# A change to a kernel

A Trainium2 kernel in raw Bass. Each change is traced through the code before it is run; then its result is given, and at the end why.

## The inputs

From the reference program:

~~~python
D_MODEL = 1024
BATCH = 1
SEQ = 256
DEPTH = 1
DEC_BATCH = 1
DEC_SEQ = 32
PAST_LEN = 128
CHUNK = 64
D_MIX = D_MODEL
HGRN_WIDTH = D_MIX // 2
HGRN_KDIM = 128
HGRN_HEADS = HGRN_WIDTH // HGRN_KDIM
HGRN_VDIM = HGRN_WIDTH // HGRN_HEADS
CONV_CH = D_MIX - HGRN_WIDTH
CONV_WIDTH = 31
IN_COLS = 4 * HGRN_WIDTH + 2 * CONV_CH
N_EXPERTS = 32
TOP_K = 4
D_FF = D_MODEL
SWIGLU_LIMIT = 7.0
SWIGLU_ALPHA = 1.702
PLE_DIM = 256
MOE_BLOCK = 128
EPS = 1e-6
kernel_name = 'hybrid_hgrn2_conformer_moe_stream_step'
_drawn_inputs = setup_inputs
def setup_inputs(seed: int = 0) -> dict:
    key = jax.random.key(seed)
    ks = jax.random.split(key, 32)
    f32 = jnp.float32
    def nrm(k, shape, scale):
        return jax.random.normal(k, shape, f32) * scale
    def gain(k, shape):
        return 1.0 + nrm(k, shape, 0.05)
    return {
        'x_prompt': nrm(ks[0], (BATCH, SEQ, D_MODEL), 1.0),
        'x_sample': nrm(ks[1], (DEC_BATCH, DEC_SEQ, D_MODEL), 1.0),
        'state_hgrn': nrm(ks[2], (DEPTH, DEC_BATCH, HGRN_HEADS, HGRN_KDIM, HGRN_VDIM), 0.5),
        'cache_conv': nrm(ks[3], (DEPTH, DEC_BATCH, CONV_WIDTH - 1, CONV_CH), 0.5),
        'p_prompt': nrm(ks[4], (DEPTH, BATCH, SEQ, PLE_DIM), 1.0),
        'p_sample': nrm(ks[5], (DEPTH, DEC_BATCH, DEC_SEQ, PLE_DIM), 1.0),
        'norm_mix': gain(ks[6], (DEPTH, D_MODEL)),
        'w_in': nrm(ks[7], (DEPTH, D_MODEL, IN_COLS), D_MODEL ** -0.5),
        'hgrn_lb_logits': nrm(ks[8], (DEPTH + 1, HGRN_WIDTH), 0.5),
        'hgrn_norm': gain(ks[9], (DEPTH, HGRN_WIDTH)),
        'conv_w': nrm(ks[10], (DEPTH, CONV_WIDTH, CONV_CH), CONV_WIDTH ** -0.5),
        'conv_b': nrm(ks[11], (DEPTH, CONV_CH), 0.01),
        'conv_ln_g': gain(ks[12], (DEPTH, CONV_CH)),
        'conv_ln_b': nrm(ks[13], (DEPTH, CONV_CH), 0.01),
        'w_out': nrm(ks[14], (DEPTH, D_MIX, D_MODEL), D_MIX ** -0.5),
        'norm_ffn': gain(ks[15], (DEPTH, D_MODEL)),
        'w_router': nrm(ks[16], (DEPTH, D_MODEL, N_EXPERTS), D_MODEL ** -0.5),
        'b_router': nrm(ks[17], (DEPTH, N_EXPERTS), 0.01),
        'w_gate_up': nrm(ks[18], (DEPTH, N_EXPERTS, D_MODEL, 2 * D_FF), D_MODEL ** -0.5),
        'b_gate_up': nrm(ks[19], (DEPTH, N_EXPERTS, 2 * D_FF), 0.01),
        'w_down': nrm(ks[20], (DEPTH, N_EXPERTS, D_FF, D_MODEL), D_FF ** -0.5),
        'b_down': nrm(ks[21], (DEPTH, N_EXPERTS, D_MODEL), 0.01),
        'w_ple': nrm(ks[22], (DEPTH, PLE_DIM, D_MODEL), PLE_DIM ** -0.5),
        'norm_ple': gain(ks[23], (DEPTH, D_MODEL)),
        'w_ple_gate': nrm(ks[24], (DEPTH, D_MODEL, D_MODEL), D_MODEL ** -0.5),
        'norm_final': gain(ks[25], (D_MODEL,)),
    }
def setup_inputs(seed=0):
    import zlib
    import numpy as np
    out = dict(_drawn_inputs(seed))
    spreads = {}
    factors = {'b_gate_up': 8.0, 'b_down': 8.0, 'norm_ple': 7.537}
    for name, (base, spread) in spreads.items():
        noise = np.random.default_rng([zlib.crc32(name.encode()), seed]).standard_normal(out[name].shape)
        drawn = base * np.exp(spread * noise) if base else spread * noise
        out[name] = __import__('jax').numpy.asarray(drawn.astype(out[name].dtype))
    for name, factor in factors.items():
        out[name] = (out[name] * factor).astype(out[name].dtype)
    return out
~~~

## The kernel

This version passes the check below. Parts that the changes do not touch are left out, as marked.

~~~python
from contextlib import ExitStack
import numpy as np
import concourse.bass as bass
from concourse import mybir
ALU = mybir.AluOpType
ACT = mybir.ActivationFunctionType
F32 = mybir.dt.float32
BF16 = mybir.dt.bfloat16
I32 = mybir.dt.int32
U32 = mybir.dt.uint32
AX = mybir.AxisListType.X
P = 128
D = 1024
DC = D // P
NB = 3
SEQ, DEC = 256, 32
T = SEQ + DEC
ROWS = [P, P, DEC]
H, KD = 4, 128
W = H * KD
CW = 31
PAD = CW - 1
UP = PAD + SEQ + PAD + DEC
CV = UP - PAD
# ... lines 25 to 35 left out
RING = 6
# ... lines 37 to 44 left out
C_ID, C_TRI, C_ONE, C_IOTA, C_MASK, C_EYE, C_OVER = 0, 128, 256, 384, 448, 640, 674
C_END = C_OVER + OVER * PAIRS
R_MIX, R_FFN, R_PLE, R_LB, R_CB, R_LG, R_LBI, R_HN, R_END = 0, 8, 16, 24, 32, 36, 40, 44, 48
R_XG = R_END + CW * H
# ... lines 49 to 65 left out
        self.engine, self.semaphore, self.count = engine, semaphore, 0
# ... lines 67 to 72 left out
def convolve(V, own, cc, w, U, out, par, done, ready):
    tap = par[:, R_END + w * H + cc:R_END + w * H + cc + 1]
    if w:
        own.engine.wait_ge(own.semaphore, done[cc])
    if w == 0:
        ins = V.tensor_scalar(out[:, cc, :], U[:, cc, 0:CV], tap, par[:, R_CB + cc:R_CB + cc + 1],
                              ALU.mult, ALU.add)
    elif w < CW - 1:
        ins = V.scalar_tensor_tensor(out=out[:, cc, :], in0=U[:, cc, w:w + CV], scalar=tap,
                                     in1=out[:, cc, :], op0=ALU.mult, op1=ALU.add)
    else:
        V.scalar_tensor_tensor(out=out[:, cc, 0:SEQ], in0=U[:, cc, w:w + SEQ], scalar=tap,
                               in1=out[:, cc, 0:SEQ], op0=ALU.mult, op1=ALU.add)
        ins = V.scalar_tensor_tensor(out=out[:, cc, SEQ:T], in0=U[:, cc, w + CV - DEC:w + CV],
                                     scalar=tap, in1=out[:, cc, CV - DEC:CV], op0=ALU.mult, op1=ALU.add)
    if w < CW - 1:
        done[cc] = own.inc(ins)
    else:
        ins.then_inc(ready, 1)
def program(nc, a, o):
    with ExitStack() as ctx:
# ... lines 94 to 97 left out
        ps = ctx.enter_context(nc.psum_tensor("ps", [P, 8, 512], F32))
        ring = sb("ring", RING * UNIT)
        cst = sb("cst", C_END)
        par = sb("par", R_XG + DC)
# ... lines 102 to 108 left out
        pT = sb("pT", 2 * T)
        def cs(at, n, rows=P):
            return cst[0:rows, at:at + n]
# ... lines 112 to 142 left out
        qf, kf, cf = ar(H * T), ar(H * T), ar(H * T)
        U_flat = ar(H * UP)
        U = blocks(U_flat, H)
        cacc = blocks(ar(H * CV), H)
# ... lines 147 to 150 left out
        So = ar(W)
# ... lines 152 to 154 left out
        mix_rows = cacc[0:DC, 2, 0:P]
        gain_rows = cacc[0:4, 1, 0:2 * P]
        crow = Kd[0:PAD, 0:W]
        A_Q = DC * T
        A_CONV = A_Q + 3 * H * T + H * UP
# ... lines 160 to 162 left out
        reset = KdT_flat[:, 0:H * T]
# ... lines 164 to 169 stand in the diff
        lq, lk = xs[:, 0:H * T], xs[:, H * T:2 * H * T]
        og = blocks(arena[:, A_Q:A_Q + NB * W])
        osq = blocks(arena[:, A_Q + NB * W:A_Q + 2 * NB * W])
        pr = blocks(xs[:, 2 * H * T:2 * H * T + NB * 256])
# ... lines 174 to 181 left out
        def h4(x):
            return blocks(x, H)
# ... lines 184 to 210 left out
        def pcol(at, n):
            return par[:, at:at + n]
# ... lines 213 to 222 stand in the diff
            "um_mm", "st_ready", "o_mm", "osq_ready", "gated", "hvar", "hsqrt", "mixa_ready", "mixa_mm", "mixa_copied",
# ... lines 224 to 231 stand in the diff
            "xt3_mm", "xt_ev", "gate_ready", "sig_ready", "up_ready", "gs_ready", "hid_ready", "hidt_mm",
# ... lines 233 to 235 left out
        full = [sem(f"ring_full{i}") for i in range(RING)]
# ... lines 237 to 242 left out
        gate0, gate1 = (place_of(PAIRS * PER + n).rearrange("p (c n) -> p c n", c=DC) for n in range(2))
# ... lines 244 to 257 stand in the diff
        @block.sync
        def _(sp):
            at_row = 0
            rows = par_rows[:, 0:P]
            for b in range(NB):
                src, r = ROW_OF[b]
                sp.dma_start(X2[0:ROWS[b], b, :], src[0, r:r + ROWS[b], :]).then_inc(S[f"x_in{b}"], 16)
                if b == 0:
                    sp.dma_start(cst[:, 0:C_TRI], a["consts"][:, 0:C_TRI]).then_inc(S["id_in"], 16)
            sp.dma_start(mix_rows, a["norm_mix"].rearrange("l (c p) -> (l c) p", p=P)).then_inc(S["mix_in"], 16)
            def w_in(u, lo, hi, done):
# ... lines 269 to 275 stand in the diff
                sp.dma_start(rows[at_row:at_row + n, :],
                             a[name].rearrange("l (c p) -> (l c) p", p=P)).then_inc(S["par_in"], 16)
                at_row += n
# ... lines 279 to 288 stand in the diff
                sp.wait_ge(S["proj_mm"], PROJ_DONE[u - RING])
                sp.dma_start(slot(u).rearrange("p (c n) -> p c n", c=DC),
                             a["w_out"][0, :, n * W:(n + 1) * W].rearrange("(c p) n -> p c n", p=P)
                             ).then_inc(full[u % RING], 16)
            sp.wait_ge(S["proj_mm"], PROJ_DONE[2])
            sp.dma_start(slot(8)[:, 0:2 * D].rearrange("p (c n) -> p c n", c=2),
                         a["w_ple"][0].rearrange("(c p) n -> p c n", p=P)).then_inc(full[8 % RING], 16)
# ... lines 296 to 320 left out
            sp.wait_ge(S["table_ready"], 1)
# ... lines 322 to 336 left out
            for b in GATE_ORDER:
                sp.wait_ge(S[f"y_ready{b}"], 2 if b == 1 else 1)
                dst = outs["yp"][0, b * P:(b + 1) * P, :] if b < 2 else outs["ys"][0]
                sp.dma_start(dst, sg[0:ROWS[b], b, :]).then_inc(S["out_done"], 16)
            sp.wait_ge(S["out_done"], 16 * 7)
        @block.tensor
        def _(pe):
# ... lines 344 to 350 stand in the diff
                for c in range(DC):
                    t = tr(ps[:, 2 + 2 * b + c // 4, (c % 4) * n:(c % 4 + 1) * n],
                           xn[0:n, b, c * P:(c + 1) * P], cs(C_ID, n, n))
                    if c % 4 == 3:
                        t.then_inc(S["xt_mm"], 1)
            def turn_params():
                pe.wait_ge(S["cst_in"], 16)
                pe.wait_ge(S["par_in"], 16 * 10)
                tr(ps[:, 1, DC:R_END + DC], par_rows[0:R_END, 0:P], cs(C_ID, R_END, R_END))
                tr(ps[:, 1, 64:64 + CW * H], par_rows[0:CW * H, P:2 * P],
# ... lines 361 to 382 stand in the diff
                return ROUND[t % 6]
# ... lines 384 to 394 stand in the diff
                    t.then_inc(S["proj_mm"], 1)
            def row_block(src, w, b, bank, ks, last, w_from=0):
                for k in ks:
                    if b < 2:
                        t = mm(ps[:, bank, :], src[:, k, b * P:(b + 1) * P], w[:, k - w_from, :],
# ... lines 400 to 406 left out
            def level(l):
                lqs, lks = (qf, kf) if l == 0 else (lq, lk)
                if l:
                    pe.wait_ge(S["lev_q"], l)
                    pe.wait_ge(S["lev_k"], l)
                else:
                    pe.wait_ge(S["kd_ready"], 1)
                    pe.wait_ge(S["q_ready"], 4)
                if l >= 2:
                    pe.wait_ge(S["lev_done"], l - 1)
                out = ps[:, 1 + l % 2, 0:NB * H * CH].rearrange("p (b h t) -> p b h t", b=NB, h=H)
                for i in range(NCH):
                    b, j = divmod(i, 4)
                    for h in range(H):
                        t = mm(out[j * CH:(j + 1) * CH, b, h, :], h4(lks)[:, h, i * CH:(i + 1) * CH],
                               h4(lqs)[:, h, i * CH:(i + 1) * CH], start=True, stop=True,
# ... lines 423 to 447 stand in the diff
            def turn_keys(b):
                if b == 2:
                    pe.wait_ge(S["kdt_ready"], 1)
                for h in range(H):
                    t = tr(ps[0:ROWS[b], 1 + b % 2, h * KD:(h + 1) * KD],
                           h4(Kd)[:, h, b * P:b * P + ROWS[b]], ident)
                t.then_inc(S["kdt_mm"], 1)
            pe.wait_ge(full[4], 16)
# ... lines 456 to 462 left out
            turn_keys(2)
# ... lines 464 to 470 stand in the diff
                    for i in chunks_of[b]:
# ... lines 472 to 510 left out
            def turn_outputs(b):
                n = ROWS[b]
                pe.wait_ge(S["mixa_ready"], b + 1)
                for c in range(4):
                    t = tr(ps[:, O_BANK[b], c * n:(c + 1) * n], og[0:n, b, c * P:(c + 1) * P], cs(C_ID, n, n))
                t.then_inc(S["mixa_mm"], 1)
# ... lines 517 to 523 left out
            pe.wait_ge(full[0], 32)
            pe.wait_ge(full[1], 32)
# ... lines 526 to 534 left out
            def out_first(b, halves=range(2)):
                if b == 0:
                    pe.wait_ge(S["st_ready"], NCH)
                pe.wait_ge(S["mixa_copied"], b + 1)
                if b == 2:
                    sample_rows(range(4))
# ... lines 541 to 580 stand in the diff
                    if c % 4 == 3:
                        t.then_inc(S["xt2_mm"], 1)
            def router(b):
                n = ROWS[b]
                pe.wait_ge(S["x2_lo"], b + 1)
                pe.wait_ge(S["x2_hi"], b + 1)
# ... lines 587 to 590 left out
            for b in range(2):
                pe.wait_ge(S["mixc_ready"], b + 1)
                for n in range(2):
                    row_block(mixT, wout[n], b, X_BANK[b][n], range(4, DC), DC - 1).then_inc(S["out_mm"], 1)
            turn_rows(0)
            pe.wait_ge(S["mixc_ready"], 3)
            sample_rows(range(4, DC)).then_inc(S["out_mm"], 1)
            turn_rows(1)
            pe.wait_ge(S["wr_ready"], 1)
            router(0)
# ... lines 601 to 606 stand in the diff
            for b2 in range(NB):
# ... lines 608 to 614 stand in the diff
                pe.wait_ge(S["sel_ready"], j + 1)
# ... lines 616 to 623 left out
            def turn_tokens(j):
                for n in range(2):
                    pe.wait_ge(S["gath_ev"], j * 2 + (n + 1))
                    for c in range(4 * n, 4 * n + 4):
                        lo = 256 * (c // 2) + c % 2
                        t = tr(ps[:, PP + n, (c % 4) * P:(c % 4 + 1) * P], gath[:, lo:lo + 255:2], ident)
                    t.then_inc(S["xt3_mm"], 1)
            pe.wait_ge(S["xs_l"], NB)
# ... lines 632 to 640 stand in the diff
                if b == 0:
# ... lines 642 to 737 left out
            def ending(steps):
                pe.wait_ge(S["gw_ev"], steps + 1)
                pe.wait_ge(S["y_ev"], steps * 2 + 2)
                def last_combine(b):
                    for n in range(2):
                        bank = LAST_BANK[2 * b + n]
# ... lines 744 to 785 left out
        def _(act):
            fn, copy = nc.scalar.activation, nc.scalar.copy
            def square(n, b, junk):
                if b or n:
                    act.wait_ge(S["sq"], NB * n + b)
                fn(junk, X2[:, b, :], ACT.Square, accum_out=ss[:, b:b + 1]).then_inc(S["sq"], 1)
            def root(n, b):
                act.wait_ge(S["nvar"], NB * n + b + 1)
                fn(rstd[:, b:b + 1], rstd[:, b:b + 1], ACT.Sqrt).then_inc(S["nsqrt"], 1)
            act.wait_ge(S["hss_ready"], 1)
            fn(hrs[:, 0:1], hss[:, 0:1], ACT.Sqrt)
            for b in range(NB):
                act.wait_ge(S[f"x_in{b}"], 16)
                if b == 2:
                    act.wait_ge(S["zero_ready"], 1)
                square(0, b, junk1)
# ... lines 802 to 817 stand in the diff
                for q in range(4):
                    ins = write(slice(0, DEC), slice(n * W + q * P, n * W + (q + 1) * P),
# ... lines 820 to 832 stand in the diff
            fn(Qd, cf, ACT.Exp).then_inc(S["ec_ready"], 1)
            act.wait_ge(S["ed_ready"], 1)
            fn(Kd, lev, ACT.Exp).then_inc(S["edx_ready"], 1)
# ... lines 836 to 851 stand in the diff
                         ).then_inc(S["v_ready"], 1)
            def keys(b):
                act.wait_ge(S["kdt_mm"], b + 1)
                if b == 0:
                    act.wait_ge(S["u_ready"], H)
                copy(KdT[0:ROWS[b], b, :], ps[0:ROWS[b], 1 + b % 2, :]).then_inc(S["kdt_ready"], 1)
# ... lines 858 to 863 left out
            def gate_sigmoid(b):
                act.wait_ge(S["proj_mm"], 19 + b + 1)
# ... lines 866 to 889 left out
            for s_ in range(2):
                copy(tails[:, s_ * W:(s_ + 1) * W], ps[0:PAD, 3 + s_, :]).then_inc(S["tail_ready"], 1)
# ... lines 892 to 896 left out
            act.dma_start(outs["ss"][0, 0].rearrange("h k v -> k h v"),
                          So.rearrange("p (h v) -> p h v", h=H)).then_inc(S["out_done"], 16)
            act.wait_ge(S["tail_ready"], 2)
            act.dma_start(outs["cp"][0, 0], tails[:, 0:W]).then_inc(S["out_done"], 16)
            act.dma_start(outs["cs"][0, 0], tails[:, W:2 * W]).then_inc(S["out_done"], 16)
            def per_layer(i):
                n, b = divmod(i, NB)
# ... lines 904 to 915 stand in the diff
            for b in range(NB):
                act.wait_ge(S["cx_ready"], b + 1)
                cols = slice(b * P, b * P + ROWS[b])
                for cc in range(H):
                    ins = fn(csq[:, cc, cols], cacc[:, cc, cols], ACT.Sigmoid, scale=pcol(R_LG + cc, 1),
# ... lines 921 to 927 stand in the diff
            def high(b):
                act.wait_ge(S["xn2_ready"], b + 1)
                n = ROWS[b]
                out = xsb[:, b, 0, :] if b < 2 else xssb[0:DEC, :]
                fn(out, X2[0:n, b, :], ACT.Copy, scale=rstd[0:n, b:b + 1]).then_inc(S["xs_h"], 1)
            def middle(b):
                act.wait_ge(*((S["xs_rh"], b + 1) if b < 2 else (S["xs_rh_s"], 1)))
                if b < 2:
                    copy(xsb[:, b, 1, :], xn2[:, b, :]).then_inc(S["xs_m"], 1)
                else:
                    copy(xssb[DEC:2 * DEC, :], xn2[DEC:2 * DEC, b, :]).then_inc(S["xs_m"], 1)
            def low(b):
                act.wait_ge(*((S["xs_rm"], b + 1) if b < 2 else (S["xs_rm_s"], 1)))
                if b < 2:
                    copy(xsb[:, b, 2, :], xn2[:, b, :]).then_inc(S["xs_l"], 1)
                else:
                    copy(xssb[2 * DEC:3 * DEC, :], xn2[2 * DEC:3 * DEC, b, :]).then_inc(S["xs_l"], 1)
            def tokens_hi(b):
                n = ROWS[b]
                act.wait_ge(S["xt2_mm"], 2 * b + 2)
                copy(hT[:, 4:8, b * P:b * P + n], ps[:, ((3, 4), (1, 2), (5, 6))[b][1], 0:4 * n].rearrange(
                    "p (c t) -> p c t", c=4)).then_inc(S["x2_hi"], 1)
# ... lines 950 to 968 left out
            low(1)
            act.wait_ge(S["top_ready"], 1)
# ... lines 971 to 985 stand in the diff
                copy_gathered(j + 1)
                for n in range(2):
                    act.wait_ge(S["gate_ready"], j * 2 + (n + 1))
                    fn(sgm, gbuf, ACT.Sigmoid, scale=ALPHA).then_inc(S["sig_ready"], 1)
# ... lines 990 to 992 left out
                for e in range(2):
# ... lines 994 to 996 left out
                    copy(ybuf[rows, 512:D], ps[64:P, 4 + e, :]).then_inc(S["y_ev"], 1)
            with act.Fori(0, PAIRS) as j:
                step(j)
            act.wait_ge(S["table_ready"], 1)
# ... lines 1001 to 1010 left out
            def gate_rows(b, n):
                act.wait_ge(S["pg_mm"], 2 * GATE_ORDER.index(b) + n + 1)
                bank = PG_BANK[2 * b + n]
# ... lines 1014 to 1050 left out
        def _(pool):
            own = Own(pool, S["pool"])
# ... lines 1053 to 1069 left out
        def _(dve):
            V = nc.vector
            own = Own(dve, S["dve"])
# ... lines 1073 to 1076 left out
            V.memset(hss, 0.0).then_inc(S["hss_ready"], 1)
            V.memset(eps_col, EPS).then_inc(S["hss_ready"], 1)
            zero_rest(X2[:, 2, :]).then_inc(S["zero_ready"], 1)
            V.memset(msk4[:, NB * E:4 * E], 0.0)
            def mean(n, b):
                dve.wait_ge(S["sq"], NB * n + b + 1)
                V.tensor_scalar(rstd[:, b:b + 1], ss[:, b:b + 1], 1.0 / D, EPS, ALU.mult, ALU.add
                                ).then_inc(S["nvar"], 1)
            def invert(n, b):
                dve.wait_ge(S["nsqrt"], NB * n + b + 1)
                link(V.reciprocal(rstd[:, b:b + 1], rstd[:, b:b + 1]))
            for b in range(NB):
                mean(0, b)
                if b:
                    invert(0, b - 1)
                    V.tensor_scalar(xn[:, b - 1, :], X2[:, b - 1, :], rstd[:, b - 1:b], None, ALU.mult
# ... lines 1093 to 1099 stand in the diff
                    t = ROWS[b]
                    dve.wait_ge(S[done], 2 * b + n + 1)
                    V.tensor_tensor(dst[:, 4 * n:4 * n + 4, b * P:b * P + t],
                                    ps[:, banks[2 * b + n], 0:4 * t].rearrange("p (c t) -> p c t", c=4),
# ... lines 1104 to 1110 stand in the diff
            link(V.tensor_tensor(lb_m, pcol(R_LB, H), pcol(R_LB + H, H), ALU.max))
            V.tensor_tensor(blocks(lb_e, 2), blocks(pcol(R_LB, 2 * H), 2),
                            lb_m.unsqueeze(1).broadcast_to([P, 2, H]), ALU.subtract).then_inc(S["lb_sub"], 1)
# ... lines 1114 to 1117 left out
            link(V.tensor_scalar(oml, lbt, -1.0, 1.0, ALU.mult, ALU.add))
# ... lines 1119 to 1131 stand in the diff
            by_chunk = cf.rearrange("p (i t) -> p i t", t=CH)
# ... lines 1133 to 1147 left out
            def level_q(l):
# ... lines 1149 to 1151 left out
                else:
                    dve.wait_ge(S["bias_ready"], 1)
                if l == 1:
                    V.tensor_tensor(lq, qf, lev, ALU.mult).then_inc(S["lev_q"], 1)
# ... lines 1156 to 1162 left out
            def masked(l):
# ... lines 1164 to 1178 left out
                V.tensor_tensor(score[0:DEC, 2], score[0:DEC, 2], stmp[0:DEC, 2], ALU.add
                                ).then_inc(S["lev_done"], 1)
# ... lines 1181 to 1224 stand in the diff
            product(3)
            taps(16)
# ... lines 1227 to 1241 left out
            def gate(b):
                bank = (0, 3, 4, 5, 6, 7)[(19 + b) % 6]
# ... lines 1244 to 1267 left out
            def outputs_gain(b):
                n = ROWS[b]
                dve.wait_ge(S["mixa_mm"], b + 1)
# ... lines 1271 to 1277 stand in the diff
            taps(3)
            gate(0)
            for i in range(4, 8):
                state(i)
                taps(2)
# ... lines 1283 to 1293 left out
            taps(2)
            gated(2)
            outputs_gain(1)
            taps(2)
# ... lines 1298 to 1304 stand in the diff
            dve.wait_ge(S["mean_mm"], 1)
# ... lines 1306 to 1310 left out
            dve.wait_ge(S["csqrt"], 1)
# ... lines 1312 to 1329 left out
            V.tensor_tensor(wrc, wrc, by_token(R_FFN, DC, E), ALU.mult).then_inc(S["wr_ready"], 1)
# ... lines 1331 to 1407 left out
            link(V.tensor_tensor(chosen, cs(C_IOTA, E).unsqueeze(1).unsqueeze(1).broadcast_to([P, NB, TOPK, E]),
                                 topf[:, :, 0:TOPK].unsqueeze(3).broadcast_to([P, NB, TOPK, E]), ALU.is_equal))
# ... lines 1410 to 1416 stand in the diff
            V.tensor_copy(posm[DEC:2 * DEC, 2, 0:E], posm[0:DEC, 2, 0:E])
            link(V.tensor_copy(posm[2 * DEC:3 * DEC, 2, 0:E], posm[0:DEC, 2, 0:E]))
            link(V.tensor_copy(cnt, ps[:, 0, NB * E:NB * E + E]))
            iota_s = cs(C_IOTA, SLOTS).unsqueeze(1).broadcast_to([P, NB * 2, SLOTS])
# ... lines 1421 to 1486 left out
            V.tensor_scalar(tbl[:, 1:1 + LIST], lcode, 2.0, None, ALU.mult).then_inc(S["table_ready"], 1)
# ... lines 1488 to 1544 left out
            def add_last(b):
                for n in range(2):
                    bank = LAST_BANK[2 * b + n]
# ... lines 1548 to 1632 left out
~~~

## The check

Each version is built for the chip and then run in the instruction-level simulator with its race detector on. The run must end, and the outputs must be finite and agree with the reference within bounds. A version can fail by a data race, a semaphore race, a deadlock, NaN or inf, wrong values, a read of memory that it has not written, or a refusal by the build. The simulator fills memory that was never written with NaN and refuses most reads of bytes that still belong to an earlier tile.

## Change 1, to the kernel above

~~~diff
--- before.py
+++ after.py
@@ -164,6 +164,8 @@
         csq = blocks(U_flat[:, 0:H * T], H)
         Ss = xs_s[:, 0:W]
         ubs = KdT_flat[:, 0:H * T]
+        def ub_gate(cc):
+            return So[:, 0:T] if cc == 0 else ubs[:, cc * T:(cc + 1) * T]
         xn = blocks(ple[:, :])
         v, g = blocks(ple[:, 0:NB * W]), blocks(ple[:, NB * W:2 * NB * W])
         ple3, X2 = blocks(ple[:, :]), blocks(acc[:, :])
@@ -213,10 +215,11 @@
         def by_token(at, n, t):
             return par[:, at:at + n].unsqueeze(2).broadcast_to([P, n, t])
         S = {n: sem(n) for n in (
-            "id_in", "cst_in", "x_in0", "x_in1", "x_in2", "mix_in", "par_in", "w_in_head", "aux_in", "p_in", "raw_in",
+            "id_in", "cst_in", "x_in0", "x_in1", "x_in2", "mix_in", "par_in", "ub_head", "ua_head", "cache_in", "aux_in", "p_in",
+            "raw_in",
             "gate_in0", "gate_in1", "wr_in", "bd_in", "nfin_in",
             "dve", "pool", "act",
-            "mix_mm", "par_mm", "hss_ready", "lb_sub", "sq", "nvar", "nsqrt", "xn_ready", "xt_mm", "ht_ready", "pt_mm", "pt_ready",
+            "params_mm", "hss_ready", "lb_sub", "sq", "nvar", "nsqrt", "xn_ready", "xt_mm", "ht_ready", "pt_mm", "pt_ready",
             "proj_mm", "ubsig_ready", "u_ready", "f_sig", "q_ready", "v_ready", "gsig_ready", "g_ready",
             "f_ready", "lnf_ready", "c_ready", "ec_ready", "ed_ready", "edx_ready", "qd_ready", "kd_ready",
             "lev_neg", "lev_exp", "lev_q", "lev_k", "lev_mm", "lev_done", "kdt_mm", "kdt_ready",
@@ -224,8 +227,8 @@
             "conv_ready", "mean_mm", "csub_ready", "csq_ready", "var_mm",
             "csqrt", "cx_ready", "cn_ready", "csig_ready", "mixc_ready", "tail_mm", "tail_ready",
             "out_mm", "x2_ready", "pl_mm", "pl_ready", "xn2_ready", "xt2_mm", "lg_mm", "top_ready",
-            "wexp", "msk_ready", "gat_ready", "pos_mm", "table_ready", "xs_h", "xs_rh", "xs_rh_s", "xs_m",
-            "xs_rm", "xs_rm_s", "xs_l", "gT_mm", "wr_ready", "x2_lo", "x2_hi", "bias_ready", "zero_ready",
+            "wexp", "msk_ready", "gat_ready", "rank_mm", "table_ready", "xs_h", "xs_rh", "xs_rh_s", "xs_m",
+            "xs_rm", "xs_rm_s", "xs_l", "wr_ready", "x2_lo", "x2_hi", "bias_ready", "zero_ready",
             "gw_zero",
             "unit_done", "oneh_ready", "sel_cur", "sel_ready", "selg_cur", "selg_ready",
             "gath_mm", "gath_ev",
@@ -244,14 +247,24 @@
         block = ctx.enter_context(nc.Block())
         outs = {n: o[i] for i, n in enumerate(("yp", "ys", "sp", "cp", "ss", "cs"))}
         GROUPS = [1, 0, 5, 4, 2, 3]
-        PROJ_DONE = [4, 8, 15, 16, 19, 22]
+        F_UNIT, Q_UNIT, UB_UNIT, UA_UNIT = 0, 1, 2, 3
+        PROJ_DONE = [6, 10, 15, 16, 19, 22]
+        ROUND = (0, 3, 4, 5, 6, 7)
+        def column_turn(u, cc):
+            if u == F_UNIT:
+                return 2 + cc
+            if u == Q_UNIT:
+                return 6 + cc
+            return (8 + 2 * cc if cc else 0) + (u - UB_UNIT)
+        def column_bank(u, cc):
+            return ROUND[column_turn(u, cc) % 6]
         O_BANK = (0, 6, 7)
         UP_BANK = (1, 2, 6, 7)
         LAST_BANK = (0, 1, 2, 3, 6, 7)
         T3_BANK = (4, 5, 0, 1, 2, 3)
         PG_BANK = (4, 5, 6, 7, 0, 1)
         GATE_ORDER = (0, 2, 1)
-        PL_BANK = (4, 4, 4, 3, 2, 7)
+        PL_BANK = (4, 1, 4, 2, 6, 7)
         PL_ORDER = (0, 2, 1, 3, 4, 5)
         X_BANK = ((1, 2), (5, 6), 7)
         ROW_OF = [(a["x_prompt"], 0), (a["x_prompt"], P), (a["x_sample"], 0)]
@@ -269,7 +282,8 @@
                 sp.dma_start(slot(u).rearrange("p (c n) -> p c n", c=DC)[:, :, lo:hi],
                              a["w_in"][0, :, GROUPS[u] * W + lo:GROUPS[u] * W + hi].rearrange(
                                  "(c p) n -> p c n", p=P)).then_inc(done, 16)
-            w_in(0, 0, W // 2, S["w_in_head"])
+            w_in(UB_UNIT, 0, P, S["ub_head"])
+            w_in(UA_UNIT, 0, P, S["ua_head"])
             sp.dma_start(cst[:, C_TRI:C_END], a["consts"][:, C_TRI:C_END]).then_inc(S["cst_in"], 16)
             for name, n in (("norm_mix", 8), ("norm_ffn", 8), ("norm_ple", 8), ("hgrn_lb_logits", 8),
                             ("conv_b", 4), ("conv_ln_g", 4), ("conv_ln_b", 4), ("hgrn_norm", 4)):
@@ -279,10 +293,13 @@
             sp.dma_start(gain_rows, a["norm_ffn"].rearrange("l (k n) -> (l k) n", n=2 * P)).then_inc(S["par_in"], 16)
             sp.dma_start(par_rows[0:CW * H, P:2 * P],
                          a["conv_w"].rearrange("l w (c p) -> (l w c) p", p=P)).then_inc(S["par_in"], 16)
-            w_in(0, W // 2, W, full[0])
+            w_in(F_UNIT, 0, W, full[F_UNIT])
             for r in range(3):
                 sp.dma_start(braw[r * E:(r + 1) * E, :], a["b_gate_up"][0]).then_inc(S["raw_in"], 16)
-            for u in range(1, 6):
+            w_in(Q_UNIT, 0, W, full[Q_UNIT])
+            w_in(UB_UNIT, P, W, full[UB_UNIT])
+            w_in(UA_UNIT, P, W, full[UA_UNIT])
+            for u in (4, 5):
                 w_in(u, 0, W, full[u])
             for n in range(2):
                 u = 6 + n
@@ -344,7 +361,7 @@
             mm, tr = nc.tensor.matmul, nc.tensor.transpose
             pe.wait_ge(S["id_in"], 16)
             pe.wait_ge(S["mix_in"], 16)
-            tr(ps[:, 1, 0:DC], mix_rows, cs(C_ID, DC, DC)).then_inc(S["mix_mm"], 1)
+            tr(ps[:, 1, 0:DC], mix_rows, cs(C_ID, DC, DC)).then_inc(S["params_mm"], 1)
             for b in range(NB):
                 n = ROWS[b]
                 pe.wait_ge(S["xn_ready"], b + 1)
@@ -361,22 +378,24 @@
                    cs(C_ID, CW * H, CW * H))
                 for r in range(2):
                     t = tr(ps[:, 1, 256 + r:256 + DC:2], gain_rows[:, r:2 * P:2], cs(C_ID, 4, 4))
-                t.then_inc(S["par_mm"], 1)
+                t.then_inc(S["params_mm"], 1)
+            def turn_cache():
+                pe.wait_ge(S["cache_in"], 16)
+                for cc in range(H):
+                    t = tr(ps[:, 2, T + cc * PAD:T + (cc + 1) * PAD], crow[:, cc * P:(cc + 1) * P],
+                           cs(C_ID, PAD, PAD))
+                t.then_inc(S["pt_mm"], 1)
             def turn_frames():
                 pe.wait_ge(S["lb_sub"], 1)
                 pe.wait_ge(S["p_in"], 16 * NB)
                 for c in range(2):
                     for b in range(NB):
-                        tr(ps[:, 1 + c, b * P:b * P + ROWS[b]], pr[0:ROWS[b], b, c * P:(c + 1) * P],
-                           cs(C_ID, ROWS[b], ROWS[b]))
-                pe.wait_ge(S["aux_in"], 16 * 3)
-                for cc in range(H):
-                    t = tr(ps[:, 2, T + cc * PAD:T + (cc + 1) * PAD], crow[:, cc * P:(cc + 1) * P],
-                           cs(C_ID, PAD, PAD))
+                        t = tr(ps[:, 1 + c, b * P:b * P + ROWS[b]], pr[0:ROWS[b], b, c * P:(c + 1) * P],
+                               cs(C_ID, ROWS[b], ROWS[b]))
                 t.then_inc(S["pt_mm"], 1)
-            ROUND = (0, 3, 4, 5, 6, 7)
-            reader = [(S["f_sig"], n + 1) for n in range(4)] + [(S["q_ready"], n + 1) for n in range(4)] + \
-                     [(S[("ubsig_ready", "u_ready")[n % 2]], n // 2 + 1) for n in range(8)]
+            gate_reader = [(S[("ubsig_ready", "u_ready")[n % 2]], n // 2 + 1) for n in range(8)]
+            reader = gate_reader[0:2] + [(S["f_sig"], n + 1) for n in range(4)] + \
+                     [(S["q_ready"], n + 1) for n in range(4)] + gate_reader[2:8]
             def free_bank(t):
                 if t >= 6:
                     pe.wait_ge(*reader[t - 6])
@@ -384,11 +403,12 @@
             def columns(u, part=range(4)):
                 w = slot(u).rearrange("p (c n) -> p c n", c=DC)
                 for cc in part:
-                    if u == 0 and cc == 0:
-                        pe.wait_ge(S["w_in_head"], 16)
-                    elif cc == (2 if u == 0 else 0):
+                    split = u in (UB_UNIT, UA_UNIT)
+                    if split and cc == 0:
+                        pe.wait_ge(S["ub_head" if u == UB_UNIT else "ua_head"], 16)
+                    elif cc == (1 if split else 0):
                         pe.wait_ge(full[u], 16)
-                    bank = free_bank(4 * u + cc if u < 2 else 8 + 2 * cc + (u - 2))
+                    bank = free_bank(column_turn(u, cc))
                     for k in range(DC):
                         t = mm(ps[:, bank, 0:T], w[:, k, cc * P:(cc + 1) * P], hT[:, k, :],
                                start=(k == 0), stop=(k == DC - 1))
@@ -423,25 +443,25 @@
                                tile_position=(0, j * CH))
                 t.then_inc(S["lev_mm"], 1)
             pe.wait_ge(S["ht_ready"], 6)
-            columns(0, [0])
+            columns(UB_UNIT, [0])
             turn_params()
-            columns(0, [1, 2, 3])
+            columns(UA_UNIT, [0])
+            turn_cache()
+            columns(F_UNIT)
             turn_frames()
-            columns(1)
-            pe.wait_ge(S["pt_ready"], 1)
-            columns(2, [0])
-            columns(3, [0])
+            columns(Q_UNIT)
+            pe.wait_ge(S["pt_ready"], 2)
+            columns(UB_UNIT, [1])
             level(0)
-            columns(2, [1])
+            columns(UA_UNIT, [1])
             level(1)
-            columns(3, [1])
+            columns(UB_UNIT, [2])
             level(2)
-            columns(2, [2])
+            columns(UA_UNIT, [2])
             level(3)
-            columns(3, [2])
-            columns(2, [3])
+            columns(UB_UNIT, [3])
             level(4)
-            columns(3, [3])
+            columns(UA_UNIT, [3])
             def rows_of(group, b):
                 row_block(hT, slot(group).rearrange("p (c n) -> p c n", c=DC), b,
                           free_bank((16 if group == 4 else 19) + b), range(DC), DC - 1).then_inc(S["proj_mm"], 1)
@@ -464,7 +484,7 @@
             pe.wait_ge(S["kdt_ready"], NB)
             pe.wait_ge(S["v_ready"], NB)
             pe.wait_ge(S["qd_ready"], 1)
-            pe.wait_ge(S["aux_in"], 16 * 3)
+            pe.wait_ge(S["aux_in"], 16 * 2)
             chunks_of = (range(0, 4), range(4, 8), range(8, 9))
             def updates(b):
                 for h in range(H):
@@ -541,40 +561,37 @@
                     return
                 for n in halves:
                     row_block(mixT, wout[n], b, X_BANK[b][n], range(4), DC - 1)
-            out_first(0)
-            turn_outputs(2)
-            out_first(1)
-            out_first(2)
-            pe.wait_ge(S["tail_ready"], 2)
-            pe.wait_ge(full[2], 32)
             wple = slot(8)[:, 0:2 * D].rearrange("p (c n) -> p c n", c=2)
             pTc = pT[:, :].rearrange("p (c t) -> p c t", c=2)
             def per_layer(i):
                 n, b = divmod(i, NB)
                 row_block(pTc, wple[:, :, n * W:(n + 1) * W], b, PL_BANK[i], range(2), 1).then_inc(S["pl_mm"], 1)
+            out_first(0)
+            turn_outputs(2)
+            out_first(1, [0])
+            pe.wait_ge(S["tail_ready"], 2)
             for cc in range(H):
                 pe.wait_ge(S["conv_ready"], cc + 1)
                 t = mm(ps[:, 3, 0:T], ones, cacc[:, cc, 0:T], start=(cc == 0), stop=(cc == H - 1))
-                if cc == 1:
-                    per_layer(0)
             t.then_inc(S["mean_mm"], 1)
-            pe.wait_ge(S["pl_ready"], 1)
-            per_layer(2)
+            out_first(1, [1])
             pe.wait_ge(S["csub_ready"], H)
             for cc in range(H):
                 pe.wait_ge(S["csq_ready"], cc + 1)
                 t = mm(ps[:, 3, 0:T], ones, csq[:, cc, :], start=(cc == 0), stop=(cc == H - 1))
             t.then_inc(S["var_mm"], 1)
-            pe.wait_ge(S["pl_ready"], 2)
-            per_layer(1)
-            pe.wait_ge(S["csqrt"], 1)
-            per_layer(3)
+            out_first(2)
+            pe.wait_ge(full[2], 32)
+            per_layer(0)
+            pe.wait_ge(S["pl_ready"], 1)
+            per_layer(2)
             TB = ((3, 4), (1, 2), (5, 6))
             def turn_rows(b):
                 n = ROWS[b]
                 pe.wait_ge(S["x2_ready"], (2, 4, 5)[b])
                 if b == 0:
-                    pe.wait_ge(S["pl_ready"], 4)
+                    pe.wait_ge(S["csqrt"], 1)
+                    pe.wait_ge(S["pl_ready"], 2)
                 for c in range(DC):
                     t = tr(ps[:, TB[b][c // 4], (c % 4) * n:(c % 4 + 1) * n],
                            X2[0:n, b, c * P:(c + 1) * P], cs(C_ID, n, n))
@@ -601,6 +618,8 @@
             turn_rows(2)
             router(1)
             router(2)
+            per_layer(1)
+            per_layer(3)
             per_layer(4)
             pe.wait_ge(S["msk_ready"], 1)
             mm(ps[:, 0, 0:4 * E], tri, msk4, start=True, stop=False, skip_group_check=True)
@@ -608,7 +627,7 @@
                 t = mm(ps[:, 0, (b2 + 1) * E:4 * E].rearrange("p (b e) -> p b e", e=E), ones,
                        msk[:, b2, :].unsqueeze(1).broadcast_to([P, NB - b2, E]),
                        start=False, stop=(b2 == NB - 1), skip_group_check=True)
-            t.then_inc(S["pos_mm"], 1)
+            t.then_inc(S["rank_mm"], 1)
             per_layer(5)
             G, PP, QQ = 0, 4, 6
             def gather(j):
@@ -632,9 +651,10 @@
             gather(0)
             turn_tokens(0)
             pe.wait_ge(S["gat_ready"], 1)
+            pe.wait_ge(S["pl_ready"], 5)
             for b in range(NB):
                 t = tr(ps[0:E, 6, b * P:b * P + ROWS[b]], gat[0:ROWS[b], b, :], cs(C_ID, ROWS[b], ROWS[b]))
-            t.then_inc(S["gT_mm"], 1)
+            t.then_inc(S["rank_mm"], 1)
             pe.wait_ge(S["bd_in"], 16)
             pe.wait_ge(S["bias_ready"], 1)
             def combine(j, b):
@@ -802,16 +822,22 @@
                 if b:
                     root(0, b - 1)
             root(0, 2)
-            act.dma_start(crow, a["cache_conv"][0, 0]).then_inc(S["aux_in"], 16)
+            act.dma_start(crow, a["cache_conv"][0, 0]).then_inc(S["cache_in"], 16)
             for b in range(NB):
                 src = a["p_prompt"][0, 0, b * P:(b + 1) * P, :] if b < 2 else a["p_sample"][0, 0]
                 act.dma_start(pr[0:ROWS[b], b, :], src).then_inc(S["p_in"], 16)
             act.dma_start(Ss.rearrange("p (h v) -> p h v", h=H),
                           a["state_hgrn"][0, 0].rearrange("h k v -> k h v")).then_inc(S["aux_in"], 16)
             act.dma_start(brow, a["b_router"].broadcast_to([P, E])).then_inc(S["aux_in"], 16)
+            def conv_gate(cc):
+                act.wait_ge(S["proj_mm"], column_turn(UB_UNIT, cc) + 1)
+                fn(ub_gate(cc), ps[:, column_bank(UB_UNIT, cc), 0:T], ACT.Sigmoid).then_inc(S["ubsig_ready"], 1)
+            conv_gate(0)
             act.wait_ge(S["lb_sub"], 1)
             fn(lb_e, lb_e, ACT.Exp).then_inc(S["act"], 1)
-            ROUND = (0, 3, 4, 5, 6, 7)
+            act.wait_ge(S["pt_mm"], 1)
+            copy(U[:, :, PAD + SEQ:PAD + SEQ + PAD],
+                 ps[:, 2, T:T + H * PAD].rearrange("p (c t) -> p c t", c=H)).then_inc(S["pt_ready"], 1)
             def rows_out(write, bank, b, n=0):
                 if b < 2:
                     return write(slice(0, P), slice(n * W, (n + 1) * W), ps[:, bank, :])
@@ -820,13 +846,11 @@
                                 ps[q * DEC:(q + 1) * DEC, bank, 0:P])
                 return ins
             for cc in range(H):
-                act.wait_ge(S["proj_mm"], cc + 1)
-                fn(h4(kf)[:, cc, :], ps[:, ROUND[cc % 6], 0:T], ACT.Sigmoid).then_inc(S["f_sig"], 1)
-            act.wait_ge(S["pt_mm"], 1)
+                act.wait_ge(S["proj_mm"], column_turn(F_UNIT, cc) + 1)
+                fn(h4(kf)[:, cc, :], ps[:, column_bank(F_UNIT, cc), 0:T], ACT.Sigmoid).then_inc(S["f_sig"], 1)
+            act.wait_ge(S["pt_mm"], 2)
             copy(pT[:, 0:T], ps[:, 1, 0:T])
-            copy(pT[:, T:2 * T], ps[:, 2, 0:T])
-            copy(U[:, :, PAD + SEQ:PAD + SEQ + PAD],
-                 ps[:, 2, T:T + H * PAD].rearrange("p (c t) -> p c t", c=H)).then_inc(S["pt_ready"], 1)
+            copy(pT[:, T:2 * T], ps[:, 2, 0:T]).then_inc(S["pt_ready"], 1)
             act.wait_ge(S["f_ready"], 1)
             fn(lev, cf, ACT.Ln).then_inc(S["lnf_ready"], 1)
             act.wait_ge(S["c_ready"], 1)
@@ -836,16 +860,17 @@
             def level(l):
                 act.wait_ge(S["lev_neg"], l)
                 fn(lev, lev, ACT.Exp).then_inc(S["lev_exp"], 1)
-            def conv_gate(cc):
-                act.wait_ge(S["proj_mm"], 8 + 2 * cc + 1)
-                fn(h4(ubs)[:, cc, :], ps[:, ROUND[(8 + 2 * cc) % 6], 0:T], ACT.Sigmoid).then_inc(S["ubsig_ready"], 1)
             level(1)
             for cc in range(H):
-                act.wait_ge(S["proj_mm"], 4 + cc + 1)
-                copy(h4(qf)[:, cc, :], ps[:, ROUND[(4 + cc) % 6], 0:T]).then_inc(S["q_ready"], 1)
-            for cc in range(H):
-                conv_gate(cc)
-                level(cc + 2)
+                act.wait_ge(S["proj_mm"], column_turn(Q_UNIT, cc) + 1)
+                copy(h4(qf)[:, cc, :], ps[:, column_bank(Q_UNIT, cc), 0:T]).then_inc(S["q_ready"], 1)
+            conv_gate(1)
+            level(2)
+            level(3)
+            conv_gate(2)
+            level(4)
+            level(5)
+            conv_gate(3)
             def values(b):
                 act.wait_ge(S["proj_mm"], 16 + b + 1)
                 rows_out(lambda rows, cols, x: copy(v[rows, b, cols], x), ROUND[(16 + b) % 6], b
@@ -904,12 +929,10 @@
                 act.wait_ge(S["pl_mm"], PL_ORDER.index(i) + 1)
                 rows_out(lambda rows, cols, x: copy(ple3[rows, b, cols], x), PL_BANK[i], b, n
                          ).then_inc(S["pl_ready"], 1)
-            per_layer(0)
             act.wait_ge(S["gated"], NB)
             for cc in range(H):
                 act.wait_ge(S["csub_ready"], cc + 1)
                 fn(csq[:, cc, :], cacc[:, cc, 0:T], ACT.Square).then_inc(S["csq_ready"], 1)
-            per_layer(2)
             act.wait_ge(S["hss_ready"], 2)
             act.wait_ge(S["var_mm"], 1)
             fn(croot, ps[:, 3, 0:T], ACT.Sqrt, scale=1.0 / W, bias=eps_col).then_inc(S["csqrt"], 1)
@@ -921,7 +944,7 @@
                              bias=pcol(R_LBI + cc, 1))
                 ins.then_inc(S["csig_ready"], 1)
                 if b < 2:
-                    per_layer((1, 3)[b])
+                    per_layer((0, 2)[b])
             fn(lb_m[:, 0:1], lb_m[:, 0:1], ACT.Sqrt)
             act.wait_ge(S["out_done"], 64)
             act.dma_start(ybuf[0:E, :], a["b_down"][0]).then_inc(S["bd_in"], 16)
@@ -971,15 +994,17 @@
             for b in range(NB):
                 fn(wts[:, b, :], top[:, b, 0:TOPK], ACT.Exp, bias=ntop[:, b:b + 1],
                    accum_out=wsum[:, b:b + 1]).then_inc(S["wexp"], 1)
+            per_layer(1)
+            low(2)
+            per_layer(3)
             per_layer(4)
-            low(2)
             def copy_gathered(j):
                 for n in range(2):
                     act.wait_ge(S["gath_mm"], j * 2 + (n + 1))
                     copy(gath[:, n * 512:(n + 1) * 512], ps[:, 4 + n, :]).then_inc(S["gath_ev"], 1)
             per_layer(5)
             copy_gathered(0)
-            act.wait_ge(S["gT_mm"], 1)
+            act.wait_ge(S["rank_mm"], 2)
             act.wait_ge(S["gw_zero"], 1)
             copy(gw[0:E, :], ps[0:E, 6, 0:T]).then_inc(S["gw_ev"], 1)
             def step(j):
@@ -1093,7 +1118,7 @@
                                     ).then_inc(S["xn_ready"], 1)
             invert(0, 2)
             V.tensor_scalar(xn[:, 2, :], X2[:, 2, :], rstd[:, 2:3], None, ALU.mult).then_inc(S["xn_ready"], 1)
-            dve.wait_ge(S["mix_mm"], 1)
+            dve.wait_ge(S["params_mm"], 1)
             link(V.tensor_copy(par[:, R_MIX:R_MIX + DC], ps[:, 1, 0:DC]))
             def columns_with_gain(dst, b, done, ready, banks, gain):
                 for n in range(2):
@@ -1104,7 +1129,7 @@
                                     by_token(gain + 4 * n, 4, t), ALU.mult).then_inc(S[ready], 1)
             for b in range(NB):
                 columns_with_gain(hT, b, "xt_mm", "ht_ready", (2, 3, 4, 5, 6, 7), R_MIX)
-            dve.wait_ge(S["par_mm"], 1)
+            dve.wait_ge(S["params_mm"], 2)
             V.tensor_copy(par[:, DC:R_END], ps[:, 1, 2 * DC:R_END + DC])
             link(V.tensor_copy(par[:, R_END:R_END + CW * H], ps[:, 1, 64:64 + CW * H]))
             link(V.tensor_copy(par[:, R_XG:R_XG + DC], ps[:, 1, 256:256 + DC]))
@@ -1119,13 +1144,33 @@
             V.memset(U[:, :, 0:PAD], 0.0)
             link(V.memset(reset, 1.0))
             link(V.memset(reset[:, 0:H * T:CH], 0.0))
+            taps_done, taps_made = {}, [0] * H
+            def tap(cc, n=1):
+                for _ in range(n):
+                    convolve(V, own, cc, taps_made[cc], U, cacc, par, taps_done, S["conv_ready"])
+                    taps_made[cc] += 1
+            def taps(n, chunks=H):
+                for _ in range(n):
+                    tap(min(range(chunks), key=lambda c: taps_made[c]))
+            def product(cc):
+                bank = column_bank(UA_UNIT, cc)
+                dve.wait_ge(S["ubsig_ready"], cc + 1)
+                dve.wait_ge(S["proj_mm"], column_turn(UA_UNIT, cc) + 1)
+                V.tensor_tensor(U[:, cc, PAD:PAD + SEQ], ps[:, bank, 0:SEQ], ub_gate(cc)[:, 0:SEQ], ALU.mult)
+                V.tensor_tensor(U[:, cc, UP - DEC:UP], ps[:, bank, SEQ:T], ub_gate(cc)[:, SEQ:T], ALU.mult
+                                ).then_inc(S["u_ready"], 1)
+                dve.wait_ge(S["u_ready"], cc + 1)
+            product(0)
+            dve.wait_ge(S["pt_ready"], 1)
             for cc in range(H):
+                taps(6, 1)
                 dve.wait_ge(S["f_sig"], cc + 1)
                 ins = V.tensor_scalar(h4(kf)[:, cc, :], h4(kf)[:, cc, :], oml[:, cc:cc + 1], lbt[:, cc:cc + 1],
                                       ALU.mult, ALU.add)
             link(ins)
             V.tensor_scalar(cf, kf, TINY, None, ALU.max).then_inc(S["f_ready"], 1)
             V.tensor_scalar(kf, kf, -1.0, 1.0, ALU.mult, ALU.add)
+            taps(2, 1)
             dve.wait_ge(S["lnf_ready"], 1)
             V.tensor_tensor_scan(cf, reset, lev, 0.0, ALU.mult, ALU.add).then_inc(S["c_ready"], 1)
             dve.wait_ge(S["c_ready"], 1)
@@ -1181,44 +1226,28 @@
             exponents(1)
             V.tensor_tensor(Kd, Kd, kf, ALU.mult).then_inc(S["kd_ready"], 1)
             link(V.tensor_copy(dec, h4(Qd)[:, :, CH - 1:T:CH]))
+            taps(2, 1)
             dve.wait_ge(S["q_ready"], H)
             V.tensor_tensor(Qd, Qd, qf, ALU.mult).then_inc(S["qd_ready"], 1)
-            taps_done, taps_made = {}, [0] * H
-            def tap(cc, n=1):
-                for _ in range(n):
-                    convolve(V, own, cc, taps_made[cc], U, cacc, par, taps_done, S["conv_ready"])
-                    taps_made[cc] += 1
-            def taps(n, chunks=H):
-                for _ in range(n):
-                    tap(min(range(chunks), key=lambda c: taps_made[c]))
-            def product(cc):
-                bank = (0, 3, 4, 5, 6, 7)[(9 + 2 * cc) % 6]
-                dve.wait_ge(S["ubsig_ready"], cc + 1)
-                dve.wait_ge(S["proj_mm"], 9 + 2 * cc + 1)
-                V.tensor_tensor(U[:, cc, PAD:PAD + SEQ], ps[:, bank, 0:SEQ], h4(ubs)[:, cc, 0:SEQ], ALU.mult)
-                V.tensor_tensor(U[:, cc, UP - DEC:UP], ps[:, bank, SEQ:T], h4(ubs)[:, cc, SEQ:T], ALU.mult
-                                ).then_inc(S["u_ready"], 1)
-                dve.wait_ge(S["u_ready"], cc + 1)
             level_q(1)
             exponents(2)
-            dve.wait_ge(S["pt_ready"], 1)
-            product(0)
             masked(0)
-            taps(8, 1)
+            taps(3, 1)
+            product(1)
+            taps(2, 2)
             level_q(2)
             exponents(3)
             masked(1)
-            product(1)
-            taps(2, 2)
+            taps(3, 2)
             level_q(3)
             exponents(4)
             masked(2)
-            taps(2, 2)
+            product(2)
+            taps(2, 3)
             level_q(4)
             exponents(5)
             masked(3)
-            product(2)
-            taps(9, 3)
+            taps(3, 3)
             level_q(5)
             masked(4)
             taps(2, 3)
@@ -1271,7 +1300,7 @@
                 V.tensor_tensor(mixT[:, 0:4, b * P:b * P + n],
                                 ps[:, O_BANK[b], 0:4 * n].rearrange("p (c t) -> p c t", c=4),
                                 by_token(R_HN, H, n), ALU.mult).then_inc(S["mixa_copied"], 1)
-            taps(22)
+            taps(21)
             for i in range(4):
                 state(i)
                 taps(1)
@@ -1298,7 +1327,6 @@
             over_root(2)
             taps(8)
             outputs_gain(2)
-            taps(CW * 2 - taps_made[0] - taps_made[1], 2)
             taps(CW * H - sum(taps_made))
             cv = cacc[:, :, 0:T]
             dve.wait_ge(S["conv_ready"], H)
@@ -1410,7 +1438,7 @@
             link(V.tensor_reduce(msk, chosen.rearrange("p b k e -> p b e k"), AX, ALU.add))
             zero_rest(msk[:, 2, :]).then_inc(S["msk_ready"], 1)
             middle_off(2)
-            dve.wait_ge(S["pos_mm"], 1)
+            dve.wait_ge(S["rank_mm"], 1)
             link(V.scalar_tensor_tensor(out=htmp, in0=ps[:, 0, 0:NB * E].rearrange("p (b e) -> p b e", b=NB),
                                         scalar=1.0, in1=msk, op0=ALU.add, op1=ALU.mult))
             link(V.tensor_scalar(posm[:, :, 0:E], htmp, -1.0, None, ALU.add))
~~~

### Trace

1. Hunks in order.
- `ub_gate(cc)`: gate chunk 0 goes to `So[:, 0:T]`, the others stay in `ubs`, the same bytes as `reset`.
- Semaphore names: `w_in_head` is replaced by `ub_head`, `ua_head`, `cache_in`. `mix_mm` and `par_mm` merge into `params_mm`; `pos_mm` and `gT_mm` merge into `rank_mm`.
- `PROJ_DONE`, `column_turn`, `column_bank`, and `PL_BANK = (4, 1, 4, 2, 6, 7)`.
- Loads: UB and UA heads first, then F, Q and the remainders.
- PE: `turn_cache` is split from `turn_frames`, both on bank 2. `reader`, `columns` and the order of levels change.
- `aux_in` falls from three DMAs to two.
- PE: `out_first`, mean, var and `per_layer` are reordered, with `pl_ready` 5 before the `gat` turns.
- ACT: `conv_gate(0)` and the halo copy move early; later gates and `per_layer` calls move.
- DVE: `product(0)` and 31 taps of chunk 0 move early.

2. Turns and banks. Issue order on PE is UB0, UA0, F0..F3, Q0..Q3, UB1, UA1, UB2, UA2, UB3, UA3. `column_turn` gives 0, 1, 2..5, 6..9, 10, 11, 12, 13, 14, 15, the same order. Banks are 0, 3, 4..7, then 0, 3, 4, 5, then 6, 7, 0, 3, 4, 5. `PROJ_DONE` of 6, 10, 15, 16 equals last turn plus one per unit.

3. Does `reader[t - 6]` name the right consumer? t=6 waits `ubsig_ready` 1 (bank 0), t=7 `u_ready` 1 (bank 3), t=8 `f_sig` 1 (bank 4), t=12 `q_ready` 1 (bank 0), t=16 index 10, `ubsig_ready` 2 (turn 10, bank 6), and t=21 index 15, `u_ready` 4. All match.

4. Weight loads. The head covers columns 0:128, exactly chunk 0; `w_in(UB_UNIT, P, W, full[UB_UNIT])` covers the rest, and `elif cc == (1 if split else 0)` waits for it. `full[2]` gets 16, then 16 more from `w_ple` after `proj_mm` 15, so the 32 wait still holds.

5. Gate storage. Can `conv_gate(1)` overwrite `reset` before the scan? ACT waits `c_ready` first, and the scan raises `c_ready`. Closed. Chunk 0 has to live elsewhere because it is written before the scan, and `So[:, 0:T]` has 288 of 512 columns. Whether `par_rows` shares it is in omitted lines. `product(0)` waits `ubsig_ready` 1 and `proj_mm` 2, so its inputs are written.

6. Halo. `turn_cache` waits `cache_in`, writes `ps[:, 2, T + cc * PAD:...]`, columns 288..407, and raises `pt_mm` to 1. ACT waits for that and copies to `U`, raising `pt_ready` to 1. DVE waits `pt_ready` 1 before the first tap. `Kd`, which holds `crow`, is overwritten by ACT only after ACT has waited `pt_mm` 1. The bytes are ordered.

7. Is bank 2 ordered between this ACT copy and the next PE writes? After `turn_cache`, PE runs `columns(F_UNIT)`, turns 2..5, with no reader wait because `if t >= 6` is false. Then `turn_frames` waits `lb_sub` 1 and `p_in` 48 and writes `ps[:, 1 + c, ...]`; for c = 1 that is bank 2, columns 0..287.
`lb_sub` is raised by DVE after its parameter copies, and it is ACT itself that waits on it before the halo copy. `p_in` comes from DMAs that ACT issued earlier. Neither implies that `copy(U[:, :, PAD + SEQ:PAD + SEQ + PAD], ps[:, 2, T:T + H * PAD]...)` has finished. The first PE wait that does imply it is `pe.wait_ge(S["pt_ready"], 2)`, after `columns(Q_UNIT)`. `columns(Q_UNIT)` itself comes after `turn_frames`, so its waits cannot help.

8. Are disjoint columns enough? The byte ranges 288..407 and 0..287 do not overlap. The Trainium skill's PSUM page says that a TensorE write and a ScalarE read in the same bank and 32-partition quadrant collide even at different addresses, and that it is for semaphores to keep them apart by bank. Both accesses cover all 128 partitions. In the version before, both groups of transposes preceded one `pt_mm`, and ACT read only after it, so the pair was ordered. Here nothing orders it. In time the copy likely ends early, since four chunks of eight matmuls stand between; that is timing, not an order.

9. Early taps. Four times `taps(6, 1)`, then 2, 2 and 3 give 31 = `CW`, so chunk 0 ends exactly with w = 30. The following `taps(2, 2)` picks chunk 1 by the minimum. `gain_rows` in chunk 1 and `mix_rows` in chunk 2 were read long before.

10. Deadlock over levels? `product(1)` needs turn 11, after PE `level(0)`, which needs `kd_ready` and `q_ready` 4. `product(2)` needs turn 13, after PE `level(2)`, which needs `lev_done` 1 from `masked(0)`, already issued if the raises match the call order. ACT `conv_gate(2)` needs turn 12, which follows PE `level(1)` and precedes `level(2)`. ACT `conv_gate(3)` follows `level(5)` and holds no later level up. No cycle shows; the bodies of `exponents` and part of `masked` are omitted.

11. `aux_in`: two DMAs remain and PE waits 32. `params_mm` goes 1, 2 with DVE waits 1, 2. `rank_mm` goes 1, 2 with DVE waiting 1 and ACT 2. PE raises both in order.

12. Per-layer banks. i=0 and i=2 use bank 4, ordered by `tail_ready` 2 and `pl_ready` 1. `turn_rows(0)` on banks 3 and 4 waits `csqrt` and `pl_ready` 2. i=1, 3, 4 use banks 1, 2, 6 after `router(1)` and `router(2)` waited `x2_lo` and `x2_hi`. The `gat` turns in bank 6 wait `pl_ready` 5, exactly i=4. Bank 7 is read by ACT before `copy_gathered(0)`. Mean and var in bank 3 follow `tail_ready` 2 and `csub_ready` 4. ACT consumes in the order 0, 2, 1, 3, 4, 5, which is `PL_ORDER`.

13. Weighing. Turn counts, bank readers, storage of the gates and the late reordering close. The one fault found is step 7: the ACT halo read of bank 2 against the PE frame transposes into the same bank and quadrants, with no semaphore path. It is present on every schedule as a missing order, though the two may rarely meet in time, and a check by bytes alone would let it through. The forecast is a PSUM bank race early in the run.

Verdict before the run: it fails with a data race (chance of passing: 44 in 100).

### Result

The version failed with a data race.

~~~text
PsumBankConflict: PSUM bank conflict (core 0): PE WRITE(ps) and the earlier Activation READ(ps) both use PSUM bank 2, partitions 0-31, and nothing orders them: the earlier instruction is Activation instruction #16 and engine PE is only synchronized with Activation instructions through #7.
Prior Instruction I-2921 : ACT TensorCopy wait:S[pt_mm]>=1 out=[dt.float32@arena_set+6046:[[19088, 128], [348, 4], [1, 30]]] in=[dt.float32@ps_set+1312:[[4096, 128], [1, 120]]]  update:S[pt_ready]++1
Current Instruction I-749 :  PE Matmult out=[dt.float32@ps_set+1024:[[4096, 128], [1, 128]]] in=[dt.float32@cst_set:[[738, 128], [1, 128]], dt.float32@xs_set+2432:[[3072, 128], [1, 128]]] start_tensor_calc=True stop_tensor_calc=True is_transpose=True tile_size=(128, 128) tile_position=(0, 0) 
~~~

## Trying a fix

Step 7 found this fault. The Activation read of `ps`, #16, is the halo copy at 1312 = 1024 + T; the PE write at 1024 is the first bank 2 frame transpose. PE is synchronized only through Activation #7, so `turn_frames` needs the copy's `pt_ready` increment.

~~~diff
--- before.py
+++ after.py
@@ -388,4 +388,5 @@
             def turn_frames():
                 pe.wait_ge(S["lb_sub"], 1)
+                pe.wait_ge(S["pt_ready"], 1)
                 pe.wait_ge(S["p_in"], 16 * NB)
                 for c in range(2):
~~~

The halo copy alone raises `pt_ready` to 1, and it needs only `pt_mm` 1, the first gate and `lb_sub`, all supplied before `turn_frames`. The new wait therefore orders bank 2 without a cycle, and the second increment still follows on ACT. Bank 1 was already covered by `lb_sub`. The remaining risk is a later fault hidden so far: storage shared with `So`, the moved levels, or the late bank reuse, some of which rests on left-out lines. Chance of passing: 72 in 100.

The patched version passed the check.

The run confirms a cure, with the early halo copy and the load order kept; no chip ran the patched version. The forecast's "it needs only `pt_mm` 1, the first gate and `lb_sub`" is false: ACT's queue also puts the waits `hss_ready`, `x_in`, `sq`, `zero_ready` and `nvar` before the copy, all independent of `turn_frames`. The wait is wider than the fault: the bank 1 transposes now wait too, although the wait could stand before c = 1.

## Why change 1 failed

The rule that decides the case is in the message and on the Trainium skill's PSUM page: two engines on one bank and quadrant conflict even at disjoint columns, unless a semaphore orders them. Before the change, the cache and frame transposes all preceded a single `pt_mm`, and ACT read bank 2 only after it.

A chip is exposed too: if the accesses overlap in time, the page gives error 1004 and wrong data in the read. The 32 matmuls between the two groups of transposes likely make overlap rare (not run), but they do not rule it out: `turn_frames` and the ACT copy both wait for `lb_sub`, and the copy also comes after ACT's `Exp`.

The trace in hindsight. The forecast was right. Steps 7 and 8 decided it. One false statement in step 7: "The first PE wait that does imply it is `pe.wait_ge(S["pt_ready"], 2)`". Turn 8 in `columns(Q_UNIT)` waits `f_sig` 1, raised by a later instruction of ACT's strict FIFO queue; it too comes after `turn_frames`, so the finding stands. Step 10 rested on left-out lines: whether `masked(0)` or `masked(1)` first raises `lev_done`. Step 5 left `So` against `par_rows` open. The patched version, which differs by one wait, settles the deadlock and storage doubts for the simulator only.

To carry over. When one group of PSUM transposes with a single ready signal is split so that its reader starts earlier, check that later writes to the same bank and quadrant are ordered after that reader, even when the columns are disjoint.
